# A change to a kernel

A Trainium2 kernel in Tile. Each change is traced through the code before it is run; then its result is given, and at the end why.

## The reference

~~~python
import numpy as np
def setup_inputs():
    B, N = 8, 2176
    return {
        "a": np.random.randn(B, N, N).astype(np.float32),
        "b": np.random.randn(B, N, N).astype(np.float32),
    }
def reference(a, b):
    prod = np.matmul(a, b)
    traces = np.diagonal(prod, axis1=1, axis2=2).sum(axis=-1)
    return traces.astype(np.float32)
import numpy as _np_drawn
_drawn = setup_inputs
def setup_inputs():
    _np_drawn.random.seed(228853995)
    return _drawn()
~~~

## The kernel

This version passes the check below.

~~~python
from contextlib import ExitStack
import concourse.bass as bass
import concourse.tile as tile
from concourse import mybir
from concourse._compat import with_exitstack
class Counted:
    def __init__(self, nc, name):
        self.sem, self.count = nc.alloc_semaphore(name), 0
    def by(self, ins, n=1):
        ins.then_inc(self.sem, n)
        self.count += n
        return self.count
@with_exitstack
def kernel_body(
    ctx: ExitStack,
    tc: tile.TileContext,
    a: bass.AP,
    b: bass.AP,
    out: bass.AP,
):
    nc = tc.nc
    P = 128
    BATCH, N, N2 = a.shape
    assert N == N2 and N % P == 0
    NT = N // P
    SIX, FIVE = 6, 5
    TWICE = 2 * SIX
    assert TWICE + FIVE == NT
    LAST = BATCH - 1
    A_FIVE, A_SIXES = 0, (FIVE * P, FIVE * P + SIX * P)
    CUT = A_SIXES[1]
    bf16 = mybir.dt.bfloat16
    f32 = mybir.dt.float32
    MUL, ADD = mybir.AluOpType.mult, mybir.AluOpType.add
    SLOTS, PRODUCTS = 3, 3
    HALF = 9 * P
    const = ctx.enter_context(tc.tile_pool(name="const", bufs=1))
    big = ctx.enter_context(tc.tile_pool(name="big", bufs=1))
    psum = ctx.enter_context(tc.tile_pool(name="psum", bufs=1, space=bass.MemoryType.PSUM))
    at = big.tile([P, NT, N], bf16, tag="at")
    a_six = big.tile([P, SIX, N], bf16, tag="a_six")
    a_five = big.tile([P, FIVE, N], bf16, tag="a_five")
    b_six = big.tile([P, TWICE, N], bf16, tag="b_six")
    b_five = big.tile([P, FIVE, N], bf16, tag="b_five")
    identity32 = const.tile([P, P], f32, tag="identity32")
    identity16 = const.tile([P, P], bf16, tag="identity16")
    ones = const.tile([P, 1], f32, tag="ones")
    sums = const.tile([P, PRODUCTS * LAST], f32, tag="sums")
    late = const.tile([P, 16], f32, tag="late")
    diagonal = const.tile([P, P], bf16, tag="diagonal")
    result = const.tile([P, BATCH], f32, tag="result")
    slots = [psum.tile([P, 8, P], f32, tag=f"aT{k}", name=f"aT{k}") for k in range(SLOTS)]
    trace_ps = psum.tile([P, P], f32, tag="trace")
    total = psum.tile([1, PRODUCTS * LAST + 16], f32, tag="total")
    groups = [(0, SIX), (SIX * P, SIX), (TWICE * P, FIVE)]
    def tiles_of(rows, start, m):
        words = rows.bitcast(f32)
        dst = at[:, :, start:start + P * m].rearrange("q v (p r) -> q v p r", r=m)
        pairs, singles = [], []
        for first, bm in groups:
            v = first // P
            if bm % 2 == 0:
                for t in range(bm // 2):
                    pairs.append((v + 2 * t, first // 2 + t, bm // 2))
            else:
                singles += [(v + r, first + r, bm) for r in range(bm)]
        for v, c0, step in pairs:
            yield (
                [(f32, r, words[:, r, c0:c0 + step * (P - 1) + 1:step]) for r in range(m)],
                dst[:, v:v + 2, :, :],
                lambda ps: ps[:, 0:m, :].bitcast(bf16).rearrange("q r (p s) -> q s p r", s=2),
            )
        each = 16 // m
        for at0 in range(0, len(singles), each):
            some = singles[at0:at0 + each]
            yield (
                [
                    (bf16, n * m + r, rows[:, r, c0:c0 + step * (P - 1) + 1:step])
                    for n, (_, c0, step) in enumerate(some) for r in range(m)
                ],
                dst[:, some[0][0]:some[0][0] + len(some), :, :],
                lambda ps, k=len(some): ps.bitcast(bf16).rearrange("q a b -> q (a b)")[
                    :, 0:k * m * P
                ].rearrange("q (n r p) -> q n p r", r=m, p=P),
            )
    five_tiles = list(tiles_of(a_five, A_FIVE, FIVE))
    six_tiles = [list(tiles_of(a_six, start, SIX)) for start in A_SIXES]
    tiles = five_tiles + six_tiles[0] + six_tiles[1]
    EACH, HEAD = len(tiles), len(five_tiles)
    SECOND = HEAD + len(six_tiles[0])
    assert len(six_tiles[0]) % SLOTS == 0
    on_vector = [n for n in range(EACH) if n % 4 == 3]
    on_scalar = [n for n in range(EACH) if n % 4 != 3]
    def flat(t):
        return t.rearrange("p r k -> p (r k)")
    def six(src):
        return src[0:TWICE * P, :].rearrange("(g p r) k -> p g (r k)", g=2, r=SIX)
    def rows_of(src, start, m, r0, r1):
        return src[start:start + P * m, :].rearrange("(p r) k -> p (r k)", r=m)[:, r0 * N:r1 * N]
    by_twos = "p (g r) k -> p g (r k)"
    def last_b(v):
        if v < TWICE:
            return b_six[:, v, :]
        return b_five[:, v - TWICE, :]
    class Piece:
        def __init__(self, v0, v1, lo=0, hi=N, parts=((0, P),)):
            self.v0, self.v1, self.lo, self.hi, self.parts = v0, v1, lo, hi, parts
            t, base = (b_six, 0) if v0 < TWICE else (b_five, TWICE)
            start, m = next((s, m) for s, m in groups if s <= v0 * P < s + m * P)
            r0, r1 = v0 - start // P, v1 - start // P
            assert r1 <= m and (v1 - v0 == 1 or (lo, hi) == (0, N))
            self.dst = flat(t[:, v0 - base:v1 - base, :])[:, lo:hi + (v1 - v0 - 1) * N]
            src = b[LAST, start:start + P * m, :].rearrange("(p r) k -> p (r k)", r=m)
            self.src = src[:, r0 * N + lo:(r1 - 1) * N + hi]
    pieces = [
        Piece(0, 3), Piece(3, 5), Piece(5, 6), Piece(6, 9), Piece(9, 12), Piece(12, 14),
        Piece(14, 15), Piece(15, 16),
        Piece(16, 17, 4 * P, N), Piece(16, 17, P, 4 * P), Piece(16, 17, 0, P),
    ]
    BEFORE, LEAVE = 2, 8
    shares = [
        (0, 0, 3, 0, CUT), (1, 3, 5, 0, CUT), (2, 5, 6, 0, CUT), (2, 0, 6, CUT, N),
        (3, 6, 9, 0, N), (4, 9, 11, 0, N), (6, 14, 15, 0, N), (7, 15, 16, HALF, N),
        (8, 16, 17, 4 * P, 8 * P),
    ]
    def on_vector_engine(v, c):
        return any(v0 <= v < v1 and lo <= c < hi for _, v0, v1, lo, hi in shares)
    words, middle = flat(b_six[:, 0:2, :].bitcast(f32)), N // 2
    nc.scalar.dma_start(out=words, in_=rows_of(a[0], A_FIVE, FIVE, 0, 1))
    nc.scalar.copy(out=a_five[:, 0, :middle], in_=words[:, :middle])
    nc.vector.tensor_copy(out=a_five[:, 0, middle:], in_=words[:, middle:])
    with tc.tile_critical(no_gpsimd_drain=True) as section:
        def counted(name):
            return Counted(nc, name)
        d_a6, d_a5, d_b6, d_b5 = (counted(f"load_{x}") for x in ("a6", "a5", "b6", "b5"))
        d_late = [counted(f"late{n}") for n in range(len(pieces))]
        zeros, ready = counted("zeros"), counted("ready")
        moved, made = nc.alloc_semaphore("moved"), nc.alloc_semaphore("made")
        free = [nc.alloc_semaphore(f"free{k}") for k in range(SLOTS)]
        scalar_done, vector_done = counted("scalar_done"), counted("vector_done")
        product, early, added = counted("product"), counted("early"), counted("added")
        parts, summed, resulted = counted("parts"), counted("summed"), counted("resulted")
        stored, idle = counted("stored"), nc.alloc_semaphore("idle")
        class Stay:
            def __init__(self, which):
                self.which, self.eng = which, nc.engines[which]
                self.regs = nc.alloc_registers(f"stay_{which.name}", engines=(which,))
                nc.regs_mov(self.regs, 0)
                self.head = f"stay_{which.name}_head"
                self.eng.br(self.head)
                nc.switch_bb(self.head)
            def mark(self):
                self.at = self.eng.mark_branch_hint_location()
            def end(self):
                after = f"stay_{self.which.name}_after"
                self.eng.br_lt(self.regs, 0, on_true=self.head, on_false=after).branch_hint(self.at)
                nc.switch_bb(after)
        gp = nc.gpsimd
        gp_stays = Stay(mybir.EngineType.Pool)
        gp_stays.mark()
        arrivals = []
        def fetch(count, dst, src, opens=False):
            reached = count.by(gp.dma_start(out=dst, in_=src), 16)
            if opens:
                arrivals.append((count.sem, reached))
        def fetch_six(n, g):
            fetch(d_a6, flat(a_six), rows_of(a[n], A_SIXES[g], SIX, 0, SIX), True)
        def fetch_pieces(some):
            for k in some:
                fetch(d_late[k], pieces[k].dst, pieces[k].src)
        for n in range(BATCH):
            r0 = 0 if n else 1
            fetch(d_a5, flat(a_five[:, r0:, :]), rows_of(a[n], A_FIVE, FIVE, r0, FIVE), True)
            if n:
                gp.wait_ge(made, EACH * n)
            fetch_six(n, 0)
            if n == 0:
                tc.wait_critical_data_deps()
                gp.wait_ge(zeros.sem, 2)
                for t in (identity32, identity16):
                    ready.by(gp.affine_select(
                        out=t, in_=t, compare_op=mybir.AluOpType.not_equal, fill=1.0, base=0,
                        pattern=[[-1, P]], channel_multiplier=1,
                    ))
            else:
                gp.wait_ge(product.sem, PRODUCTS * n - 1)
            if n < LAST:
                fetch(d_b6, b_six.rearrange(by_twos, g=2), six(b[n]))
            else:
                fetch_pieces(range(BEFORE))
            gp.wait_ge(made, EACH * n + SECOND)
            fetch_six(n, 1)
            if n:
                gp.wait_ge(product.sem, PRODUCTS * n)
            if n < LAST:
                fetch(d_b5, flat(b_five), rows_of(b[n], TWICE * P, FIVE, 0, FIVE))
            else:
                fetch_pieces(range(BEFORE, len(pieces)))
        for _ in range(20):
            gp.sem_inc(idle)
        gp.drain()
        sp = nc.sync
        for sem, reached in arrivals:
            sp.wait_ge(sem, reached)
            sp.sem_inc(moved, 1)
        pe = nc.tensor
        class Loop:
            def __init__(self, name, turns):
                self.name, self.turns = name, turns
                self.regs = nc.alloc_registers(name, engines=(mybir.EngineType.PE,))
                nc.regs_mov(self.regs, 0)
                pe.br(f"{name}_head")
                nc.switch_bb(f"{name}_head")
            def mark(self):
                self.at = pe.mark_branch_hint_location()
            def end(self):
                nc.regs_alu(self.regs, self.regs, 1, op=ADD)
                pe.br_lt(
                    self.regs, self.turns, on_true=f"{self.name}_head", on_false=f"{self.name}_end",
                ).branch_hint(self.at)
                nc.switch_bb(f"{self.name}_end")
        def transposes(some, base):
            pe.wait_ge(moved, 1).then_inc(moved, -1)
            uses = [0] * SLOTS
            for n, (moves, _, _) in enumerate(some):
                k = (base + n) % SLOTS
                uses[k] += 1
                pe.wait_ge(free[k], uses[k])
                for dtype, place, src in moves:
                    if dtype == f32:
                        last = pe.transpose(slots[k][:, place, :], src, identity32)
                    else:
                        ps16 = slots[k].bitcast(bf16).rearrange("q a b -> q (a b)")
                        last = pe.transpose(ps16[:, place * P:(place + 1) * P], src, identity16)
                last.then_inc(made, 1)
            for k in range(SLOTS):
                pe.sem_inc(free[k], -uses[k])
        pe.wait_ge(ready.sem, 3)
        for k in range(SLOTS):
            pe.sem_inc(free[k])
        pe_stays = Stay(mybir.EngineType.PE)
        batches = Loop("batches", BATCH)
        transposes(five_tiles, 0)
        halves = Loop("halves", 2)
        halves.mark()
        transposes(six_tiles[0], HEAD)
        halves.end()
        batches.mark()
        batches.end()
        pe_stays.mark()
        pe.wait_ge(product.sem, PRODUCTS * LAST)
        early.by(pe.matmul(total[:, 0:PRODUCTS * LAST], ones, sums, start=True, stop=True))
        pe.wait_ge(scalar_done.sem, BATCH)
        pe.wait_ge(vector_done.sem, BATCH)
        work = []
        for k, piece in enumerate(pieces):
            for v in range(piece.v0, piece.v1):
                row = last_b(v)
                for c in range(piece.lo, piece.hi, P):
                    if not on_vector_engine(v, c):
                        work.append((k, at[:, v, c:c + P], row[:, c:c + P]))
        waited = -1
        for w, (k, x, y) in enumerate(work):
            if k != waited:
                if k == LEAVE:
                    pe.wait_ge(parts.sem, len(shares) - 1)
                    pe_stays.end()
                pe.wait_ge(d_late[k].sem, d_late[k].count)
                waited = k
            ins = pe.matmul(trace_ps, x, y, start=w == 0, stop=w == len(work) - 1)
        added.by(ins)
        act = nc.scalar
        act_stays = Stay(mybir.EngineType.Activation)
        act_stays.mark()
        for n in range(BATCH):
            for t in on_scalar:
                _, dst, view = tiles[t]
                if t == on_scalar[0] and n:
                    act.wait_ge(product.sem, PRODUCTS * n)
                act.wait_ge(made, EACH * n + t + 1)
                ins = act.copy(out=dst, in_=view(slots[t % SLOTS]))
                if t != on_scalar[-1]:
                    ins.then_inc(free[t % SLOTS], 1)
                else:
                    scalar_done.by(ins)
        dve = nc.vector
        dve_stays = Stay(mybir.EngineType.DVE)
        dve_stays.mark()
        ready.by(dve.memset(ones, 1.0))
        for t in (identity32, identity16):
            zeros.by(dve.memset(t, 0.0))
        def multiply_reduce(x, y, acc, out=None):
            return dve.tensor_tensor_reduce(
                out=x if out is None else out, in0=x, in1=y, scale=1.0, scalar=0.0,
                op0=MUL, op1=ADD, accum_out=acc,
            )
        def copies(n, some):
            for t in some:
                _, dst, view = tiles[t]
                if t == on_vector[0] and n:
                    dve.wait_ge(product.sem, PRODUCTS * n)
                dve.wait_ge(made, EACH * n + t + 1)
                ins = dve.tensor_copy(out=dst, in_=view(slots[t % SLOTS]))
                if t != on_vector[-1]:
                    ins.then_inc(free[t % SLOTS], 1)
                else:
                    vector_done.by(ins)
        def late_part(cols):
            k, v0, v1, lo, hi = shares[cols]
            dve.wait_ge(d_late[k].sem, d_late[k].count)
            if v1 - v0 > 1:
                x, y = at[:, v0:v1, lo:hi], b_six[:, v0:v1, lo:hi]
            else:
                x, y = at[:, v0, lo:hi], last_b(v0)[:, lo:hi]
            parts.by(multiply_reduce(x, y, late[:, cols:cols + 1]))
        first = [t for t in on_vector if t < SECOND]
        second = [t for t in on_vector if t >= SECOND]
        for n in range(LAST):
            def product_of(k, load, x, y):
                dve.wait_ge(load.sem, 16 * (n + 1))
                at_col = PRODUCTS * n + k
                product.by(multiply_reduce(x, y, sums[:, at_col:at_col + 1]))
            copies(n, first)
            dve.wait_ge(made, EACH * n + SECOND)
            product_of(0, d_b6, at[:, 0:TWICE, 0:CUT], b_six[:, :, 0:CUT])
            copies(n, second)
            dve.wait_ge(vector_done.sem, n + 1).then_inc(free[on_vector[-1] % SLOTS], 1)
            dve.wait_ge(scalar_done.sem, n + 1).then_inc(free[on_scalar[-1] % SLOTS], 1)
            product_of(1, d_b6, at[:, 0:TWICE, CUT:N], b_six[:, :, CUT:N])
            product_of(2, d_b5, flat(at[:, TWICE:NT, :]), flat(b_five))
        copies(LAST, first)
        dve.wait_ge(made, EACH * LAST + SECOND)
        late_part(0)
        late_part(1)
        copies(LAST, second[:1])
        late_part(2)
        copies(LAST, second[1:])
        dve.wait_ge(made, EACH * BATCH)
        for cols in range(3, 6):
            late_part(cols)
        dve.wait_ge(early.sem, 1)
        dve.reduce_sum(
            out=result[:1, 0:LAST],
            in_=total[:, 0:PRODUCTS * LAST].rearrange("o (b n) -> o b n", n=PRODUCTS),
            axis=mybir.AxisListType.X,
        )
        dve.wait_ge(scalar_done.sem, BATCH)
        for cols in range(6, len(shares)):
            late_part(cols)
        cols = len(shares)
        dve.wait_ge(added.sem, 1)
        parts.by(multiply_reduce(identity32, trace_ps, late[:, cols:cols + 1], out=diagonal))
        cols += 1
        pe.wait_ge(parts.sem, cols)
        summed.by(pe.matmul(
            total[:, PRODUCTS * LAST:PRODUCTS * LAST + cols], ones, late[:, :cols], start=True, stop=True,
        ))
        dve.wait_ge(summed.sem, 1)
        resulted.by(dve.reduce_sum(
            out=result[:1, LAST:], in_=total[:, PRODUCTS * LAST:PRODUCTS * LAST + cols],
            axis=mybir.AxisListType.X,
        ))
        dve_stays.end()
        act.wait_ge(resulted.sem, 1)
        stored.by(act.dma_start(
            out=out.rearrange("(a b) -> a b", a=1), in_=result[:1, :],
        ), 16)
        act_stays.end()
        gp.wait_ge(resulted.sem, 1)
        gp_stays.end()
    landed = gp.to_reg(16)
    awaited = gp.wait_ge(stored.sem, landed).then_inc(stored.sem, 1)
    tc.add_manual_dep(
        awaited.ins, section.name,
        mybir.DependencyInfo(mybir.DependencyClass.NoSync, mybir.DependencyReason.DATA),
    )
_INS = ['a', 'b']
_OUTS = [((8,), 'float32')]
def kernel(**inputs):
    import numpy as _np
    import concourse.bacc as _bacc
    import concourse.tile as _tile
    from concourse import mybir as _mybir
    from concourse.bass_utils import run_bass_kernel_spmd as _run
    nc = _bacc.Bacc("TRN2", target_bir_lowering=False, num_devices=1)
    arrays, args = {}, []
    for name in _INS:
        a = _np.ascontiguousarray(inputs[name])
        if a.dtype.kind in "iu":
            a = a.astype(_np.int64)
        arrays[f"in_{name}_dram"] = a
        args.append(nc.dram_tensor(f"in_{name}_dram", a.shape, _mybir.dt.from_np(a.dtype), kind="ExternalInput").ap())
    for i, (shape, dtype) in enumerate(_OUTS):
        dt = _mybir.dt.from_np(_np.dtype(dtype))
        args.append(nc.dram_tensor(f"out_{i}_dram", shape, dt, kind="ExternalOutput").ap())
    with _tile.TileContext(nc) as tc:
        kernel_body(tc, *args)
    r = _run(nc, [arrays], core_ids=[0])
    got = tuple(r.results[0][f"out_{i}_dram"] for i in range(len(_OUTS)))
    return got[0]
~~~

## The check

Each version is built for the chip and then run in the instruction-level simulator with its race detector on. The run must end, and the outputs must be finite and agree with the reference within bounds. A version can fail by a data race, a semaphore race, a deadlock, NaN or inf, wrong values, a read of memory that it has not written, or a refusal by the build. The simulator fills memory that was never written with NaN and refuses most reads of bytes that still belong to an earlier tile. Tile gives a tile its slot at its first write; tiles of one tag take their slots in the order in which the code first writes them, while other ready work may be reordered; a deadlock over slots is found when the kernel is built.

## Change 1, to the kernel above

~~~diff
--- before.py
+++ after.py
@@ -33,7 +33,6 @@
     f32 = mybir.dt.float32
     MUL, ADD = mybir.AluOpType.mult, mybir.AluOpType.add
     SLOTS, PRODUCTS = 3, 3
-    HALF = 9 * P
     const = ctx.enter_context(tc.tile_pool(name="const", bufs=1))
     big = ctx.enter_context(tc.tile_pool(name="big", bufs=1))
     psum = ctx.enter_context(tc.tile_pool(name="psum", bufs=1, space=bass.MemoryType.PSUM))
@@ -91,6 +90,8 @@
     assert len(six_tiles[0]) % SLOTS == 0
     on_vector = [n for n in range(EACH) if n % 4 == 3]
     on_scalar = [n for n in range(EACH) if n % 4 != 3]
+    last_on_vector = [n for n in on_vector if n < SECOND] + [SECOND + j for j in (1, 4, 7)]
+    last_on_scalar = [n for n in range(EACH) if n not in last_on_vector]
     def flat(t):
         return t.rearrange("p r k -> p (r k)")
     def six(src):
@@ -120,8 +121,7 @@
     BEFORE, LEAVE = 2, 8
     shares = [
         (0, 0, 3, 0, CUT), (1, 3, 5, 0, CUT), (2, 5, 6, 0, CUT), (2, 0, 6, CUT, N),
-        (3, 6, 9, 0, N), (4, 9, 11, 0, N), (6, 14, 15, 0, N), (7, 15, 16, HALF, N),
-        (8, 16, 17, 4 * P, 8 * P),
+        (3, 6, 9, 0, N), (4, 9, 11, 0, N), (6, 14, 15, 0, N), (8, 16, 17, 4 * P, 8 * P),
     ]
     def on_vector_engine(v, c):
         return any(v0 <= v < v1 and lo <= c < hi for _, v0, v1, lo, hi in shares)
@@ -140,6 +140,7 @@
         scalar_done, vector_done = counted("scalar_done"), counted("vector_done")
         product, early, added = counted("product"), counted("early"), counted("added")
         parts, summed, resulted = counted("parts"), counted("summed"), counted("resulted")
+        passed = counted("passed")
         stored, idle = counted("stored"), nc.alloc_semaphore("idle")
         class Stay:
             def __init__(self, which):
@@ -236,8 +237,6 @@
             for k in range(SLOTS):
                 pe.sem_inc(free[k], -uses[k])
         pe.wait_ge(ready.sem, 3)
-        for k in range(SLOTS):
-            pe.sem_inc(free[k])
         pe_stays = Stay(mybir.EngineType.PE)
         batches = Loop("batches", BATCH)
         transposes(five_tiles, 0)
@@ -263,7 +262,7 @@
         for w, (k, x, y) in enumerate(work):
             if k != waited:
                 if k == LEAVE:
-                    pe.wait_ge(parts.sem, len(shares) - 1)
+                    pe.wait_ge(passed.sem, 1)
                     pe_stays.end()
                 pe.wait_ge(d_late[k].sem, d_late[k].count)
                 waited = k
@@ -273,19 +272,24 @@
         act_stays = Stay(mybir.EngineType.Activation)
         act_stays.mark()
         for n in range(BATCH):
-            for t in on_scalar:
+            mine = last_on_scalar if n == LAST else on_scalar
+            for t in mine:
                 _, dst, view = tiles[t]
-                if t == on_scalar[0] and n:
+                if t == mine[0] and n:
                     act.wait_ge(product.sem, PRODUCTS * n)
                 act.wait_ge(made, EACH * n + t + 1)
                 ins = act.copy(out=dst, in_=view(slots[t % SLOTS]))
-                if t != on_scalar[-1]:
+                if t != mine[-1]:
                     ins.then_inc(free[t % SLOTS], 1)
                 else:
                     scalar_done.by(ins)
+        act.wait_ge(d_late[LEAVE - 1].sem, d_late[LEAVE - 1].count)
+        passed.by(act.copy(out=a_five[:, 0, 0:1856], in_=a_five[:, 1, 0:1856]))
         dve = nc.vector
         dve_stays = Stay(mybir.EngineType.DVE)
         dve_stays.mark()
+        for k in range(SLOTS):
+            dve.sem_inc(free[k])
         ready.by(dve.memset(ones, 1.0))
         for t in (identity32, identity16):
             zeros.by(dve.memset(t, 0.0))
@@ -294,14 +298,14 @@
                 out=x if out is None else out, in0=x, in1=y, scale=1.0, scalar=0.0,
                 op0=MUL, op1=ADD, accum_out=acc,
             )
-        def copies(n, some):
+        def copies(n, some, final):
             for t in some:
                 _, dst, view = tiles[t]
                 if t == on_vector[0] and n:
                     dve.wait_ge(product.sem, PRODUCTS * n)
                 dve.wait_ge(made, EACH * n + t + 1)
                 ins = dve.tensor_copy(out=dst, in_=view(slots[t % SLOTS]))
-                if t != on_vector[-1]:
+                if t != final:
                     ins.then_inc(free[t % SLOTS], 1)
                 else:
                     vector_done.by(ins)
@@ -320,21 +324,22 @@
                 dve.wait_ge(load.sem, 16 * (n + 1))
                 at_col = PRODUCTS * n + k
                 product.by(multiply_reduce(x, y, sums[:, at_col:at_col + 1]))
-            copies(n, first)
+            copies(n, first, on_vector[-1])
             dve.wait_ge(made, EACH * n + SECOND)
             product_of(0, d_b6, at[:, 0:TWICE, 0:CUT], b_six[:, :, 0:CUT])
-            copies(n, second)
+            copies(n, second, on_vector[-1])
             dve.wait_ge(vector_done.sem, n + 1).then_inc(free[on_vector[-1] % SLOTS], 1)
             dve.wait_ge(scalar_done.sem, n + 1).then_inc(free[on_scalar[-1] % SLOTS], 1)
             product_of(1, d_b6, at[:, 0:TWICE, CUT:N], b_six[:, :, CUT:N])
             product_of(2, d_b5, flat(at[:, TWICE:NT, :]), flat(b_five))
-        copies(LAST, first)
+        copies(LAST, first, last_on_vector[-1])
         dve.wait_ge(made, EACH * LAST + SECOND)
         late_part(0)
         late_part(1)
-        copies(LAST, second[:1])
+        second = last_on_vector[len(first):]
+        copies(LAST, second[:1], second[-1])
         late_part(2)
-        copies(LAST, second[1:])
+        copies(LAST, second[1:], second[-1])
         dve.wait_ge(made, EACH * BATCH)
         for cols in range(3, 6):
             late_part(cols)
@@ -344,6 +349,7 @@
             in_=total[:, 0:PRODUCTS * LAST].rearrange("o (b n) -> o b n", n=PRODUCTS),
             axis=mybir.AxisListType.X,
         )
+        dve.wait_ge(vector_done.sem, BATCH)
         dve.wait_ge(scalar_done.sem, BATCH)
         for cols in range(6, len(shares)):
             late_part(cols)
~~~

### Trace

1. The diff, hunk by hunk.
 - `HALF` goes.
 - `last_on_vector` and `last_on_scalar` give batch 7 its own split of tiles.
 - `shares` drops the v=15 entry, leaving 8 entries.
 - A semaphore `passed` is added.
 - The initial `free[k]` increments move from PE to the start of DVE.
 - The PE wait before piece 8 changes from `parts` to `passed`.
 - ACT walks `mine`, then waits for `d_late[7]` and copies `a_five[:, 1, 0:1856]` onto `a_five[:, 0, 0:1856]`.
 - `copies` takes `final`.
 - DVE in batch 7 uses the new `second`, and waits for `vector_done` before the last shares.

2. Numbers. NT=17, CUT=1408. Each `tiles_of` yields 6 pair tiles. The 5 singles then give 2 tiles at m=5 (three each) and 3 tiles at m=6 (two each). So HEAD=8, each six has 9 tiles, SECOND=17, EACH=26. `on_vector` is 3,7,11,15,19,23, and the last entry of `on_scalar` is 25. `last_on_vector` is 3,7,11,15,18,21,24. `last_on_scalar` is the rest, ending 17,19,20,22,23,25. Every tile has exactly one copier in batch 7.

3. Does the moved `dve.sem_inc(free[k])` leave an ambiguous wait? PE waits for `free[0] >= 1` before tile 0. The only other increments of `free[0]` come from copies, which wait for `made >= t + 1` and so follow that PE wait. For tile 3, `free[0] >= 2` needs DVE's first increment plus the copy of tile 0, already in sequence. A slot has one tile outstanding, so its increments form a chain. `pe.wait_ge(ready.sem, 3)` also needs DVE's memset of `ones`, issued after the increments. DVE reaches them with no wait ahead of them in its printed stream, so no cycle forms. The `Stay` branch tests 0 < 0 and never repeats them.

4. Are the decrements balanced? Tiles 0 to 7 use the slots 3,3,2 times; each nine uses them 3,3,3 times. PE has waited for `uses[k]` before subtracting it. In batches 0 to 6, tiles 23 (slot 2) and 25 (slot 1) are released by DVE's waits for `vector_done` and `scalar_done`; these still name `on_vector[-1]` and `on_scalar[-1]`, and `copies` there receives `on_vector[-1]` as final. Tile 24 releases slot 0 itself.

5. Batch 7 releases. Slot 0 holds 18,21,24; slot 1 holds 19,22,25; slot 2 holds 17,20,23. Tile 21 needs the release of 18, and 24 that of 21; both are DVE copies with `t != final`, final being 24. Tile 22 needs 19, and 25 needs 22; tile 20 needs 17, and 23 needs 20; all are ACT copies that increment. Tiles 24 and 25 increment the done semaphores instead, and no later transpose needs them. Tile 23's increment of `free[2]` is merely left over.

6. Can DVE and ACT block each other in batch 7? DVE runs 18, `late_part(2)`, 21, 24. `late_part(2)` needs `d_late[2]`; gpsimd issues it after `made >= 199` and `product >= 21`, both independent of tile 18. ACT's copies wait only on `made` and, before the first, on `product >= 21`, also independent of tile 18. No cycle.

7. Do DVE's late reads follow the copies? `made >= 199` means tiles 14,15,16 were transposed, which needed 11,12,13 released. Tiles 8 to 10 fill v 0 to 5, so `late_part(0)` and `late_part(1)` are covered, and `late_part(2)` too. After `made >= 208`, tiles 23,24,25 needed 20,21,22 released, and earlier ones are released by the chain. Index 3 reads v 0 to 5 beyond CUT: tiles 17,18,19. Index 4 reads v 6 to 8: tiles 20,21. Index 5 reads v 9,10: tiles 21,22. DVE's own copies 18 and 21 come back through `free`, PE and `made`, so the same-engine read after write is closed by a semaphore, one of the cures that the Trainium skill's Vector page names.

8. Index 6 is v=14, which tile 24 fills, now a DVE copy that no `made` value covers. Is its completion waited for? Added line: `dve.wait_ge(vector_done.sem, BATCH)`, before `late_part(6)`. The columns written by ACT are behind `scalar_done`. Index 7 is v=16, columns 512 to 1023, tile 25 and earlier ones for its parts; covered the same way.

9. Coverage of the trace. v 0 to 10 and 14 are on DVE; v 11,12,13,15 and the rest of 16 fall to PE through `on_vector_engine`. v=15 is now 17 more matmuls under k=7, with `d_late[7]` waited for. Nothing is lost or counted twice.

10. Does losing the PE wait on `parts` expose anything? PE's matmuls read `at` blocks disjoint from those DVE overwrites with `out=x`. `trace_ps` is read after `added`. `late` is read after `pe.wait_ge(parts.sem, cols)`. Here 8 shares plus the diagonal make 9 increments and cols=9, and columns 0 to 8 of `late` are all written. `total` needs 21+9=30 of 37 columns. DVE's early read of `total` precedes its later `parts` increments, so PE's second write there is ordered behind it.

11. PSUM banks: each slot is 4096 bytes, two banks; three slots take six, `trace` and `total` one each, eight in all. Each slot still has one reader, released before PE rewrites. The Trainium skill's PSUM page makes any access by two engines at the same time to a shared bank and quadrant a collision; `trace_ps` and `total` stay separate banks, so PE accumulating while DVE reads `total` is safe.

12. The new ACT copy writes `a_five[:, 0]`. Who else touches it? Batch 7's load is the last; its arrival passes SP, `moved`, PE and `made`. The last reads are transposes 0 to 7 of batch 7. ACT's tile 25 waited for `made >= 208`, after all of them. The source row 1 was loaded by that same DMA. Width 1856 fits in 2176, both operands are bf16 in SBUF, and nobody reads the result.

13. Can `passed` hang? ACT needs `d_late[7]`, which gpsimd issues after `product >= 21`. PE sees k in the order 4,5,7,8,9,10, so the `LEAVE` branch is met once. ACT waits for nothing from PE after the transposes. `passed` gets one increment and one wait.

14. PE enters the late matmuls after `scalar_done >= 8` and `vector_done >= 8`. Tiles 25 and 24 are the last copies in their engines' orders, and the skill describes both queues as strict FIFO. Both counters still gain exactly one per batch.

15. Weighing: no fault was found. The riskiest access is DVE's read of v=14 after its own copy of tile 24, closed by `dve.wait_ge(vector_done.sem, BATCH)`. Next is the ACT overwrite of `a_five`, closed by the `made` wait for tile 25. The forecast is that the version passes.

Verdict before the run: it passes the check (chance of passing: 90 in 100).

### Result

The version passed the check.

## Why change 1 passed

A near version failed with a data race:

~~~text
RaceCondition: Single-core race (core 0)
READ(at_64) without proper synchronization with prior op WRITE(at_64) which is DVE instruction #101, but this READ is only synchronized with DVE instructions through #100.
Prior Instruction I-1010 : DVE TensorCopy wait:S[made]>=207 out=[dt.bfloat16@at_64_set+31872:[[36992, 128], [2176, 2], [1, 768]]] in=[dt.bfloat16@aT0_76_set:[[2048, 128], [768, 2], [1, 128], [128, 6]]]  update:S[vector_done]++1
[cut]
~~~

From that version to this one:

~~~diff
--- before.py
+++ after.py
@@ -350,4 +350,5 @@
             axis=mybir.AxisListType.X,
         )
+        dve.wait_ge(vector_done.sem, BATCH)
         dve.wait_ge(scalar_done.sem, BATCH)
         for cols in range(6, len(shares)):
~~~

The riskiest place is v=14 in batch 7. `last_on_vector` is 3, 7, 11, 15, 18, 21, 24, so tile 24, which fills v=14 and 15 from column 1408 on, becomes a DVE copy, and `late_part(6)` reads v=14 on the same engine. Tile 24 is `final`: it increments `vector_done`, not `free[0]`, so no later transpose or `made` value vouches for it. `dve.wait_ge(vector_done.sem, BATCH)` closes it.

The near version lacked only that line. Its message names the `TensorCopy` with `wait:S[made]>=207` (182+24+1, tile 24), output offset 31872 = 14·2176+1408 and update `vector_done`. It says a READ was synchronized with DVE only through #100, while the write is #101. The reader is not printed; likely it is `late_part(6)`, since PE waits on `vector_done` itself.

Before change 1, tile 24 was copied by ACT, so `dve.wait_ge(scalar_done.sem, BATCH)` protected the same read.

The deciding rule is that same-engine program order does not make a read after write safe. It comes from the message and the Vector skill page, which agree. The DVE copies of tiles 18 and 21 come back through `free`, PE and `made`.

The trace in hindsight. Step 8 decided it, naming the v=14 read and the added wait; step 15 ranked it first. Three details are false. Step 2: "three each" and "two each"; five singles split 3+2 at m=5 and 2+2+1 at m=6, though the tile counts 8 and 9 stand. Step 8: "tile 25 and earlier ones for its parts"; columns 512 to 1023 of v=16 come from tile 7 (to 639) and tile 16 (from 640), while tile 25 starts at column 1408. Step 9: "17 more matmuls"; v=15 now has 17 matmuls on PE in all, but PE already did the 9 blocks below the old `HALF` (column 1152), so only 8 are new. Step 14 takes completion of earlier copies, such as ACT's tile 23, from FIFO order; the simulator's pass shows that its checker accepts this and settles nothing about the chip. The pass settles the doubts about `passed`, the moved `free` increments and the batch 7 releases for the simulator.

To carry over. When a copy moves to the engine that later reads its result, check that a semaphore carrying that copy's completion is waited for before the read, above all for the last copy, which increments a different semaphore from the others.
